# A change to a kernel

A Trainium2 kernel in raw Bass. Each change is traced through the code before it is run; then its result is given, and at the end why.

## The inputs

From the reference program:

~~~python
D_MODEL = 1024
BATCH = 1
SEQ = 1024
DEPTH = 1
DEC_BATCH = 8
DEC_SEQ = 1
PAST_LEN = 1024
PAGE_SIZE = 128
MIX_WIDTH = D_MODEL
HEAD_DIM = 64
CONV_A_WIDTH = MIX_WIDTH // 4
CONV_A_KERNEL = 31
H_DELTA = (3 * MIX_WIDTH) // (8 * HEAD_DIM)
H_FOX = (3 * MIX_WIDTH) // (8 * HEAD_DIM)
DELTA_WIDTH = H_DELTA * HEAD_DIM
FOX_WIDTH = H_FOX * HEAD_DIM
SHORT_CONV = 4
DELTA_CHUNK = 64
Q_BLOCK = 128
FORGET_BIAS_INIT = 2.0
D_FF = ((-(-8 * D_MODEL // 3) + 255) // 256) * 256
SPLITS = [
    CONV_A_WIDTH,
    2 * CONV_A_WIDTH,
    2 * CONV_A_WIDTH + 3 * DELTA_WIDTH,
    2 * CONV_A_WIDTH + 4 * DELTA_WIDTH,
    2 * CONV_A_WIDTH + 4 * DELTA_WIDTH + H_DELTA,
    2 * CONV_A_WIDTH + 4 * DELTA_WIDTH + 2 * H_DELTA,
    2 * CONV_A_WIDTH + 4 * DELTA_WIDTH + 2 * H_DELTA + 3 * FOX_WIDTH,
]
N_IN = SPLITS[-1] + H_FOX
kernel_name = 'hymba_conformer_gdn_fox_step'
~~~

The reference program's inputs, by name, type and shape:

~~~text
x_prompt: float32 [1, 1024, 1024]
x_sample: float32 [8, 1, 1024]
cache_k: float32 [1, 80, 128, 6, 64]
cache_v: float32 [1, 80, 128, 6, 64]
cache_logf: float32 [1, 80, 128, 6]
page_table: int32 [8, 8]
state_conv_a: float32 [1, 8, 30, 256]
state_conv_b: float32 [1, 8, 3, 1152]
state_delta: float32 [1, 8, 6, 64, 64]
w_in: float32 [1, 1024, 3218]
conv_a_w: float32 [1, 31, 256]
conv_a_b: float32 [1, 256]
ln_a_g: float32 [1, 256]
ln_a_b: float32 [1, 256]
conv_b_w: float32 [1, 4, 1152]
a_log: float32 [1, 6]
dt_bias: float32 [1, 6]
norm_b_g: float32 [1, 64]
f_bias: float32 [1, 6]
w_out: float32 [1, 1024, 1024]
g_pre_mix: float32 [1, 1024]
g_post_mix: float32 [1, 1024]
g_pre_ffn: float32 [1, 1024]
g_post_ffn: float32 [1, 1024]
w_gate: float32 [1, 1024, 2816]
w_up: float32 [1, 1024, 2816]
w_down: float32 [1, 2816, 1024]
~~~

## The kernel

This version passes the check below. Parts that the changes do not touch are left out, as marked.

~~~python
from contextlib import ExitStack
import concourse.bass as bass
import numpy as np
from concourse import mybir
F32 = mybir.dt.float32
F32R = mybir.dt.float32r
I32 = mybir.dt.int32
ALU = mybir.AluOpType
ACT = mybir.ActivationFunctionType
AX_X = mybir.AxisListType.X
P = 128
D = 1024
SEQ = 1024
NS = 8
T = SEQ + NS
KD = D // P
NG = 3
TG = T // NG
# ... lines 19 to 23 left out
DW = H * HD
CA = 256
KA = 31
KB = 4
DFF = 2816
NF = DFF // P
# ... lines 30 to 33 left out
COL_BETA = 2 * CA + 4 * DW
COL_QC = COL_BETA + 2 * H
COL_VC = COL_QC + 2 * DW
N_IN = COL_VC + DW + H
NV = DW + 3 * H
FIRST_TILES = COL_BETA // P
QC_TILES = 2 * DW // P
NPROJ = FIRST_TILES + QC_TILES
T_A, T_GATE, T_QB, T_KB, T_VB, T_Z, T_QC, T_KC = 0, 2, 4, 7, 10, 13, 16, 19
# ... lines 43 to 46 left out
G_PRE_MIX, G_POST_MIX, G_PRE_FFN, G_POST_FFN, CONV_A_B, LN_G, LN_B, CONV_A_W = 0, 8, 16, 24, 32, 34, 36, 38
# ... lines 48 to 52 left out
O_VTOK = O_CONST + 16640
O_PROJ = O_VTOK + 9 * NV * 4 + 24
O_H = O_PROJ + NPROJ * T * 4
O_W = O_H + 2 * KD * T * 4
O_END = 229344
COLS = KD * T * 4
# ... lines 59 to 66 left out
class Phase(ExitStack):
    def __init__(self, nc):
        super().__init__()
        self.nc, self.own = nc, []
# ... lines 71 to 75 left out
def semaphores(nc, ctx, *names):
    got = [nc.alloc_semaphore(n) for n in names]
    ctx.own.extend(got)
    return got
def constants(nc, m):
    off = O_CONST
# ... lines 82 to 92 left out
    m.ones = put("ones", [P, P])
# ... lines 94 to 99 left out
    m.cols_a = put("cols_a", [P, N_COLS_A])
# ... lines 101 to 108 left out
    at = nc.alloc_sbuf_tensor_at
# ... lines 110 to 114 left out
    off = O_FOX + 3 * NS * NPAGE * H * 4 + 288
# ... lines 116 to 140 left out
def load_and_transpose(nc, m):
    with Phase(nc) as ctx:
# ... lines 143 to 147 left out
        ps = ctx.enter_context(nc.psum_tensor("ps_xT", [P, 2, KD, P], F32))
        ps_cols = ctx.enter_context(nc.psum_tensor("ps_cols", [P, 512], F32))
        const_in, params_in, cols_done, x_turned, x_copied_even, x_spilled = semaphores(
            nc, ctx, "const_in", "params_in", "cols_done", "x_turned", "x_copied_even", "x_spilled")
        x_in = semaphores(nc, ctx, *[f"x_in{n}" for n in range(4)])
        cols_turned, x_copied_odd = semaphores(nc, ctx, "cols_turned", "x_copied_odd")
        x_copied = (x_copied_even, x_copied_odd)
        tiles = NC + 1
        with nc.Block() as block:
            @block.sync
            def _(sp):
                sp.dma_start(m.ident[:], m.tables[0]).then_inc(const_in, 16)
                for n in range(tiles):
                    if n >= 4:
                        sp.wait_ge(x_turned, n - 3)
                    if n < NC:
                        sp.dma_start(x_rows[:, n % 4], m.x_prompt[0, n * P:(n + 1) * P]).then_inc(x_in[n % 4], 16)
                    else:
                        sp.dma_start(x_rows[0:NS, n % 4], m.x_sample[:, 0]).then_inc(x_in[n % 4], 16)
                sp.wait_ge(x_copied_even, (tiles + 1) // 2)
                sp.wait_ge(x_copied_odd, tiles // 2)
                sp.dma_start(m.xT_dram, m.xT[:]).then_inc(x_spilled, 16)
                sp.wait_ge(x_spilled, 16)
            @block.scalar
            def _(act):
# ... lines 173 to 192 left out
                for n in range(1, tiles, 2):
                    act.wait_ge(x_turned, n + 1)
                    act.copy(m.xT[:, :, n * P:n * P + P], ps[:, 1]).then_inc(x_copied_odd, 1)
            @block.tensor
            def _(pe):
                pe.wait_ge(const_in, 10 * 16)
                for n in range(tiles):
                    rows = P if n < NC else NS
                    pe.wait_ge(x_in[n % 4], 16 * (n // 4 + 1))
                    if n >= 2:
                        pe.wait_ge(x_copied[n % 2], n // 2)
                    for k in range(KD):
                        last = pe.transpose(ps[:, n % 2, k, 0:rows], x_rows[0:rows, n % 4, k * P:(k + 1) * P],
                                            m.ident[0:rows, 0:rows])
                    last.then_inc(x_turned, 1)
                pe.wait_ge(params_in, 15 * 16)
                pe.transpose(ps_cols[:, 0:N_COLS_A], rows_a[:], m.ident[0:N_COLS_A, 0:N_COLS_A])
                pe.transpose(ps_cols[:, P:P + N_COLS_B], rows_b[:], m.ident[0:N_COLS_B, 0:N_COLS_B]).then_inc(
                    cols_turned, 1)
            @block.vector
            def _(dve):
                for n in range(0, tiles, 2):
                    w = P if n < NC else NS
                    dve.wait_ge(x_turned, n + 1)
                    dve.tensor_copy(m.xT[:, :, n * P:n * P + w], ps[:, 0, :, 0:w]).then_inc(x_copied_even, 1)
                for c, v in enumerate((RMS_EPS, LN_EPS, 1.0)):
                    dve.memset(m.eps[:, c:c + 1], v).then_inc(cols_done, 1)
                dve.wait_ge(cols_turned, 1)
                dve.tensor_copy(m.cols_a[:], ps_cols[:, 0:N_COLS_A]).then_inc(cols_done, 1)
                dve.tensor_copy(m.cols_b[:], ps_cols[:, P:P + N_COLS_B]).then_inc(cols_done, 1)
class Chain:
    def __init__(self, eng, sem):
        self.eng, self.sem, self.n = eng, sem, 0
# ... lines 226 to 242 left out
        last = pe.matmul(ps[:, g, t:t + TT], inv[:, c:c + 1].to_broadcast([TT, P]), m.ident[0:TT, 0:TT], start=True, stop=True)
    return last
def rms_norm(nc, m, tag, src, g, hi, lo, tmp_at):
    with Phase(nc) as ctx:
# ... lines 247 to 249 left out
        ps = ctx.enter_context(nc.psum_tensor(f"{tag}_ps", [P, NG, 512], F32))
        squared, summed, with_eps, rooted, inverted, spread, scaled, hi_done, lo_done, chain = semaphores(
            nc, ctx, *[f"{tag}_{n}" for n in ("squared", "summed", "with_eps", "rooted", "inverted", "spread",
                                              "scaled", "hi_done", "lo_done", "chain")])
        with nc.Block() as block:
            @block.scalar
            def _(act):
                for k in range(KD):
                    if k >= 2:
                        act.wait_ge(summed, k - 1)
                    act.activation(sq[:, k % 2], src[:, k], ACT.Square).then_inc(squared, 1)
                root(act, small, with_eps).then_inc(rooted, 1)
                for k in range(KD):
                    act.wait_ge(scaled, k + 1)
                    act.copy(hi[:, k], sq[:, k % 2]).then_inc(hi_done, 1)
            @block.tensor
            def _(pe):
                for k in range(KD):
                    pe.wait_ge(squared, k + 1)
                    for c in range(NT):
                        last = pe.matmul(ps_sum[:, c:c + 1], sq[:, k % 2, c * TT:(c + 1) * TT], m.ones[:, 0:1],
                                         start=(k == 0 and c == 0), stop=(k == KD - 1), skip_group_check=True)
                    last.then_inc(summed, 1)
                pe.wait_ge(inverted, 1)
                spread_tokens(pe, m, ps, small[:, 1]).then_inc(spread, 1)
            @block.vector
            def _(dve):
                step = Chain(dve, chain)
                dve.wait_ge(summed, KD)
                dve.tensor_scalar(small[:, 0], ps_sum[:, 0:NT], 1.0 / D, RMS_EPS, ALU.mult, ALU.add).then_inc(
# ... lines 280 to 282 left out
                def scale(k):
                    if k >= 2:
                        dve.wait_ge(lo_done, k - 1)
                    dve.scalar_tensor_tensor(
                        out=sq[:, k % 2].rearrange("p (g t) -> p g t", g=NG),
                        in0=src[:, k].rearrange("p (g t) -> p g t", g=NG), scalar=m.cols_a[:, g + k:g + k + 1],
                        in1=ps[:, :, 0:TG], op0=ALU.mult, op1=ALU.mult).then_inc(scaled, 1)
                scale(0)
                for k in range(KD):
                    if k + 1 < KD:
                        scale(k + 1)
                    dve.wait_ge(hi_done, k + 1)
                    dve.tensor_tensor(lo[:, k], sq[:, k % 2], hi[:, k].bitcast(F32), ALU.subtract).then_inc(lo_done, 1)
class WeightRing:
    def __init__(self, nc, ctx, tag, off):
        at = nc.alloc_sbuf_tensor_at
# ... lines 299 to 305 stand in the diff
        w_hi, w_lo_2_ahead, multiplied_2_ahead, copied_2_ahead = semaphores(
# ... lines 307 to 313 stand in the diff
                    with sp.Fori(0, tiles // 2) as i:
                        for s in range(2):
                            sp.wait_ge(w_lo_2_ahead, i * 2 + (t0 + s + 1))
                            sp.dma_start(ring.raw[s][:], w.rearrange("(k p) n -> p k n", p=P)[
# ... lines 318 to 359 stand in the diff
        raw = at("wv_raw", [P, KD, NV], F32, offset=O_PROJ)
        w_hi = at("wv_hi", [P, KD, NV], F32R, offset=O_PROJ + KD * NV * 4)
        w_lo = at("wv_lo", [P, KD, NV], F32R, offset=O_PROJ + 2 * KD * NV * 4)
        ps = ctx.enter_context(nc.psum_tensor("ps_rows", [P, 4, 512], F32))
        w_in, hi_cut, lo_cut, multiplied, copied = semaphores(
            nc, ctx, "wv_in", "wv_hi_cut", "wv_lo_cut", "rows_multiplied", "rows_copied")
        w = m.w_in[0].rearrange("(k p) n -> p k n", p=P)
        cleared, = semaphores(nc, ctx, "rows_cleared")
        with nc.Block() as block:
            @block.gpsimd
            def _(pool):
                pool.memset(m.vtok[:, NC], 0.0).then_inc(cleared, 1)
            @block.sync
            def _(sp):
                for k in range(KD):
                    sp.dma_start(raw[:, k, 0:DW + H], w[:, k, COL_VC:N_IN]).then_inc(w_in, 16)
                sp.dma_start(raw[:, :, DW + H:NV], w[:, :, COL_BETA:COL_QC]).then_inc(w_in, 16)
            @block.scalar
            def _(act):
                act.wait_ge(w_in, 16 * (KD + 1))
                for k in range(KD):
                    act.copy(w_hi[:, k], raw[:, k]).then_inc(hi_cut, 1)
            @block.vector
            def _(dve):
                for k in range(KD):
                    dve.wait_ge(hi_cut, k + 1)
                    dve.tensor_tensor(w_lo[:, k], raw[:, k], w_hi[:, k].bitcast(F32), ALU.subtract).then_inc(lo_cut, 1)
                for c in range(NC + 1):
                    rows = P if c < NC else NS
                    dve.wait_ge(multiplied, c + 1)
                    if c == NC:
                        dve.wait_ge(cleared, 1)
                    dve.tensor_copy(m.vtok[0:rows, c], ps[0:rows, c % 4, 0:NV]).then_inc(copied, 1)
            @block.tensor
            def _(pe):
                for c in range(NC + 1):
                    rows = P if c < NC else NS
                    if c >= 4:
                        pe.wait_ge(copied, c - 3)
                    for k in range(KD):
                        if c == 0:
                            pe.wait_ge(lo_cut, k + 1)
                        for n, (a, b) in enumerate(((hi, w_hi), (lo, w_hi), (hi, w_lo))):
                            last = pe.matmul(ps[0:rows, c % 4, 0:NV], a[:, k, c * P:c * P + rows], b[:, k],
                                             start=(k == 0 and n == 0), stop=(k == KD - 1 and n == 2))
                    last.then_inc(multiplied, 1)
def convolve(nc, m):
# ... lines 407 to 414 stand in the diff
        sb_rows = at("cv_sb_rows", [NS * (KB - 1), 3 * DW], F32, offset=off + 2048)
        sa = at("cv_sa", [P, 2, NS, KA - 1], F32, offset=off + 6656)
        sb = at("cv_sb", [P, 9, NS, KB - 1], F32, offset=off + 8576)
        tap_a = at("cv_tap_a", [P, NS, KA - 1], F32, offset=off + 9440)
        part = at("cv_part", [P, NS], F32, offset=off + 10400)
        part_b = at("cv_part_b", [P, 9 * NS], F32, offset=off + 10432)
        tap_b = at("cv_tap_b", [P, 9, NS, KB - 1], F32, offset=off + 21344)
        a_rows = at("cv_a_rows", [KA - 1 + NS, CA], F32, offset=off + 10720)
        b_rows = at("cv_b_rows", [KB - 1 + NS, 3 * DW], F32, offset=off + 11744)
        k_rows = at("cv_k_rows", [P, 2, DW], F32, offset=off + 16384)
# ... lines 425 to 444 stand in the diff
        w_b = lambda j, tap, n=1: m.cols_b[:, 9 * tap + j:9 * (tap + n - 1) + j + 1:9]
        y_a = m.yT[:, 0:2]
        with nc.Block() as block:
            @block.sync
            def _(sp):
                for e in range(2):
                    sp.dma_start(sa_rows[:, e], m.state_conv_a[0, e * 4:(e + 1) * 4].rearrange(
                        "b w c -> (b w) c")).then_inc(states_in, 16)
                sp.dma_start(sb_rows[:], m.state_conv_b[0].rearrange("b w c -> (b w) c")).then_inc(states_in, 16)
                sp.dma_start(m.o_conv_a_s[0, :, 0:KA - 2], m.state_conv_a[0, :, 1:KA - 1]).then_inc(stored, 16)
                sp.dma_start(m.o_conv_b_s[0, :, 0:KB - 2], m.state_conv_b[0, :, 1:KB - 1]).then_inc(stored, 16)
                sp.wait_ge(b_rows_done, 1)
                sp.dma_start(m.o_conv_b_p[0, 0], b_rows[0:KB - 1]).then_inc(stored, 16)
                sp.dma_start(m.o_conv_b_s[0, :, KB - 2], b_rows[KB - 1:KB - 1 + NS]).then_inc(stored, 16)
                sp.wait_ge(a_rows_done, 1)
                sp.dma_start(m.o_conv_a_p[0, 0], a_rows[0:KA - 1]).then_inc(stored, 16)
                sp.dma_start(m.o_conv_a_s[0, :, KA - 2], a_rows[KA - 1:KA - 1 + NS]).then_inc(stored, 16)
# ... lines 462 to 475 left out
                sp.wait_ge(stored, 16 * 8)
            @block.tensor
            def _(pe):
                for j in range(9):
                    last = pe.transpose(ps_rows[0:11, j // 3, j % 3 * P:j % 3 * P + P],
                                        m.proj[:, T_QB + j, SEQ - KB + 1:T], m.ident[:])
                last.then_inc(b_turned, 1)
                pe.wait_ge(states_in, 48)
                for e in range(2):
                    for j in range(2):
                        pe.transpose(ps_state[:, 0, (2 * j + e) * 120:(2 * j + e + 1) * 120],
                                     sa_rows[:, e, j * P:(j + 1) * P], m.ident[0:120, 0:120])
                for j in range(9):
# ... lines 489 to 495 stand in the diff
                for c in range(NC + 1):
                    rows = P if c < NC else NS
                    if c >= 2:
                        pe.wait_ge(k_copied, c - 1)
                    for j in range(PAIRS):
                        last = pe.transpose(ps_k[0:rows, c % 2, j * P:(j + 1) * P],
                                            m.proj[:, T_KC + j, c * P:c * P + rows], m.ident[:])
# ... lines 503 to 512 left out
                for c in range(NT):
                    g, t = divmod(c * TT, TG)
                    last = pe.transpose(ps_rows[0:2 * H, g, t:t + TT], small[:, 1, c * 2 * H:(c + 1) * 2 * H],
                                        m.ident[0:TT, 0:TT])
                last.then_inc(b_inv_turned, 1)
                pe.wait_ge(b_inv_copied, 1)
                for j in range(6):
                    if j >= 1:
                        pe.wait_ge(b_normed, j)
                    for g in range(NG):
# ... lines 523 to 533 stand in the diff
                    pe.wait_ge(a_squared, j + 1)
                    for c in range(NT):
                        last = pe.matmul(ps_k[0:TT, 1, c:c + 1], acc[:, j, c * TT:(c + 1) * TT], m.ones[:, 0:1],
                                         start=(j == 0 and c == 0), stop=(j == 1), skip_group_check=True)
                last.then_inc(a_summed, 1)
                pe.wait_ge(a_inverted, 1)
                spread_tokens(pe, m, ps_rows, small_a[:, 1]).then_inc(a_spread, 1)
# ... lines 541 to 547 stand in the diff
                last.then_inc(b_rows_done, 1)
# ... lines 549 to 556 stand in the diff
                    rows = P if c < NC else NS
                    act.wait_ge(k_turned, c + 1)
                    if c >= 2:
                        act.wait_ge(k_stored[c % 2], 16 * (c // 2))
                    act.copy(k_rows[0:rows, c % 2], ps_k[0:rows, c % 2, 0:DW]).then_inc(k_copied, 1)
                for j in range(3):
                    act.activation(m.proj[:, T_Z + j], m.proj[:, T_Z + j], ACT.Silu).then_inc(z_silu, 1)
                with act.Fori(0, 3) as i:
                    for s in range(3):
                        act.wait_ge(b_conv, i * 15 + 5 * (s + 1))
                        act.activation(m.proj[:, bass.ds(i * 3 + (T_QB + s), 1), :].rearrange("p a t -> p (a t)"),
                                       acc[:, s], ACT.Silu).then_inc(b_silu_3_ahead, 1)
                for j in range(6):
# ... lines 570 to 573 left out
                    act.activation(acc[:, j % 3], m.proj[:, T_QB + j], ACT.Square).then_inc(b_squared, 1)
# ... lines 575 to 577 left out
                act.copy(grouped(acc[0:2 * H, 0]), ps_rows[0:2 * H, :, 0:TG]).then_inc(b_inv_copied, 1)
                for j in range(2):
                    act.wait_ge(a_centred, j + 1)
                    act.activation(acc[:, j], y_a[:, j], ACT.Square).then_inc(a_squared, 1)
                root(act, small_a, a_eps).then_inc(a_rooted, 1)
                for j in range(2):
                    act.wait_ge(a_scaled, j + 1)
                    act.activation(y_a[:, j], y_a[:, j], ACT.Silu, scale=m.cols_a[:, LN_G + j:LN_G + j + 1],
# ... lines 586 to 592 stand in the diff
                                               max_val=NPHYS - 1)
                        pool.dma_start(m.fs_logf[:, b, g], m.cache_logf[0, bass.ds(page, 1)].rearrange(
                            "a t h -> (a t) h")).then_inc(m.logf_in, 16)
# ... lines 596 to 603 stand in the diff
                        [P, NS, KA - 1]), ALU.mult))
# ... lines 605 to 612 stand in the diff
                step(last)
                step(dve.tensor_reduce(part_b[:], tap_b[:].rearrange("p j b w -> p (j b) w"), AX_X, ALU.add))
                dve.wait_ge(b_turned, 1)
                with dve.Fori(0, 3) as i:
                    for s in range(3):
                        tile = m.proj[:, bass.ds(i * 3 + (T_QB + s), 1), :].rearrange("p a t -> p (a t)")
                        w = lambda tap: m.cols_b[:, bass.ds(i * 3 + (9 * tap + s), 1)]
                        dve.wait_ge(b_silu_3_ahead, i * 3 + (s + 1))
                        dve.tensor_scalar(acc[:, s, 0:T], tile, w(3), None, ALU.mult).then_inc(b_conv, 1)
                        for n, tap in enumerate((2, 1, 0)):
                            dve.wait_ge(b_conv, i * 15 + (s * 5 + n + 1))
                            dve.scalar_tensor_tensor(out=acc[:, s, n + 1:SEQ], in0=tile[:, 0:SEQ - n - 1],
                                                     scalar=w(tap), in1=acc[:, s, n + 1:SEQ],
# ... lines 626 to 643 stand in the diff
                for j in range(6):
                    dve.wait_ge(b_spread, j + 1)
                    tile = grouped(m.proj[:, T_QB + j])
                    dve.scalar_tensor_tensor(out=tile, in0=tile, scalar=SCALE if j < 3 else 1.0,
                                             in1=ps_rows[:, :, 0:TG], op0=ALU.mult, op1=ALU.mult).then_inc(b_normed, 1)
# ... lines 649 to 655 stand in the diff
                inverse_root(dve, step, small_a, a_rooted).then_inc(a_inverted, 1)
                dve.wait_ge(a_spread, 1)
                for j in range(2):
                    dve.tensor_tensor(grouped(y_a[:, j]), grouped(y_a[:, j]), ps_rows[:, :, 0:TG],
                                      ALU.mult).then_inc(a_scaled, 1)
def gates(nc, m):
    with Phase(nc) as ctx:
        off = O_H + KD * T * 4
        at = nc.alloc_sbuf_tensor_at
# ... lines 665 to 671 left out
        args, exps, ones, logs, chain, stored, done = semaphores(
            nc, ctx, "gt_args", "gt_exps", "gt_ones", "gt_logs", "gt_chain", "gt_stored", "gt_done")
        spread = lambda v: v.unsqueeze(1).broadcast_to([P, n, H])
        raw = m.vtok[:, :, DW:NV]
# ... lines 676 to 680 left out
        turned, rows_done, own_done, own_spread, later_summed, biased = semaphores(
            nc, ctx, *["gt_" + t for t in ("turned", "rows_done", "own_done", "own_spread", "later_summed", "biased")])
        flat = lambda t: t.rearrange("p b g h -> p (b g h)")
        with nc.Block() as block:
            @block.sync
            def _(sp):
                sp.wait_ge(done, 1)
                sp.dma_start(m.o_f_p[0, 0].rearrange("(c p) h -> p c h", p=P), m.gates[:, 0:NC, 0:H]).then_inc(
                    stored, 16)
                sp.dma_start(m.o_f_s[0, :, 0], m.gates[0:NS, NC, 0:H]).then_inc(stored, 16)
                sp.wait_ge(stored, 32)
            @block.tensor
            def _(pe):
# ... lines 694 to 701 left out
                pe.matmul(ps_bias[:, 0:NS * NPAGE * H], m.ones[:], flat(later[:]), start=False, stop=True).then_inc(
# ... lines 703 to 710 left out
            def _(act):
                act.activation(rate[:], m.rows6[:, H:2 * H], ACT.Exp).then_inc(exps, 1)
                act.activation(b[:], raw[:, :, H:2 * H], ACT.Exp, scale=-1.0).then_inc(exps, 1)
                act.wait_ge(args, 1)
                act.activation(e[:], w[:], ACT.Exp, scale=-1.0).then_inc(exps, 1)
                act.wait_ge(ones, 1)
# ... lines 717 to 719 left out
                act.copy(k_rows[:], ps_k[0:NS, 0:DW]).then_inc(rows_done, 1)
                act.copy(m.fs_v_cols[:].rearrange("p m b -> p (m b)"), ps_v[:, 0:PAIRS * NS]).then_inc(rows_done, 1)
# ... lines 722 to 726 left out
            def _(dve):
# ... lines 728 to 736 left out
                dve.sem_inc(ones, 1)
# ... lines 738 to 753 left out
                dve.tensor_tensor(own[:], own[:], m.gates[0:NS, NC, 0:H], ALU.subtract).then_inc(own_done, 1)
                dve.memset(later[:, :, NPAGE - 1], 0.0).then_inc(later_summed, 1)
                dve.wait_ge(m.logf_in, 16 * NS * NPAGE)
                for g in reversed(range(NPAGE - 1)):
                    dve.wait_ge(later_summed, NPAGE - 1 - g)
                    dve.tensor_tensor(later[:, :, g], later[:, :, g + 1], m.fs_logf[:, :, g + 1], ALU.add).then_inc(
                        later_summed, 1)
def delta_rule(nc, m):
    with Phase(nc) as ctx:
        off = O_H + KD * T * 4
# ... lines 764 to 790 left out
        ps = ctx.enter_context(nc.psum_tensor("dl_ps", [P, 8, 512], F32))
# ... lines 792 to 802 left out
        (staged, gate_staged, cum_ready, exp_ready, beta_ready, prod_ready, diff_done, decay_done, q_exp_done,
         beta_used, lower_done, qk_done, lower_turned, t_init, tt_init, kv_turned_1, rhs_done, x_done, y_done,
         tt_done, t_done, w_done, neg_w_done, v_done, v_copied, q_decayed_1, o_done, o_copied_2, s_done,
         s_updated_1, chain, s_zero, final_stored, cums_copied, sequence_set, q_spread, q_used, scored) = semaphores(nc, ctx, *["dl_" + n for n in names])
        with nc.Block() as block:
            @block.sync
            def _(sp):
                load_pages(sp, m, m.cache_k, 0, m.fs_keys, m.keys_in)
                load_pages(sp, m, m.cache_v, 0, m.fs_values[0], m.values_in[0])
                for b in range(1, NS + 1):
                    sp.wait_ge(scored, b)
                    if b < NS:
                        load_pages(sp, m, m.cache_k, b, m.fs_keys, m.keys_in)
                load_pages(sp, m, m.cache_v, 1, m.fs_values[1], m.values_in[1])
                sp.wait_ge(s_updated_1, NC + 1)
                for e in range(2):
                    sp.dma_start(m.o_delta_p[0, 0].rearrange("(m e) k v -> e k m v", e=2)[e],
                                 m.state[half(e)]).then_inc(final_stored, 16)
                sp.wait_ge(final_stored, 32)
# ... lines 822 to 1029 left out
        off = O_H + KD * T * 4
        at = nc.alloc_sbuf_tensor_at
# ... lines 1032 to 1057 left out
        ps = ctx.enter_context(nc.psum_tensor("ds_ps", [P, 8, 512], F32))
# ... lines 1059 to 1079 left out
            def _(sp):
                for e in range(2):
                    for i in range(PAIRS):
                        sp.dma_start(state[half(e), :, i], m.state_delta[0, :, 2 * i + e].rearrange(
                            "b k v -> k b v")).then_inc(states_in, 16)
                sp.wait_ge(x_chain, 5)
                for e in range(2):
                    for i in range(PAIRS):
                        sp.dma_start(m.o_delta_s[0, :, 2 * i + e].rearrange("b k v -> k b v"),
                                     state[half(e), :, i]).then_inc(stored, 16)
                sp.wait_ge(stored, 96)
# ... lines 1091 to 1244 left out
        off = O_H + KD * T * 4
# ... lines 1246 to 1253 left out
        before = put("before", [P, NC, H])
# ... lines 1255 to 1297 left out
            def _(sp):
                for b in range(EARLY, NS):
                    load_pages(sp, m, m.cache_v, b, m.fs_values[b], m.values_in[EARLY])
            @block.gpsimd
            def _(pool):
                pool.wait_ge(neg_c_done, 1)
                with pool.Fori(0, PAIRS) as j:
                    pool.wait_ge(pair_done_1, j + 1)
                    pool.tensor_copy(neg_c2[:], neg_c[:, bass.ds(j * 2, 2)]).then_inc(bias_staged, 1)
# ... lines 1307 to 1463 left out
            def _(act):
                for k in range(KD):
                    act.copy(hi[:, k], src[:, k]).then_inc(hi_cut, 1)
            @block.vector
            def _(dve):
                for k in range(KD):
                    dve.wait_ge(hi_cut, k + 1)
                    dve.tensor_tensor(lo[:, k], src[:, k], hi[:, k].bitcast(F32), ALU.subtract).then_inc(lo_cut, 1)
def add_normed(nc, m, tag, src, g, base, tmp_at, spill=None, rows_out=None):
    with Phase(nc) as ctx:
# ... lines 1474 to 1477 left out
        ps = ctx.enter_context(nc.psum_tensor(f"{tag}_ps", [P, NG, 512], F32))
        ps_rows = ctx.enter_context(nc.psum_tensor(f"{tag}_ps_rows", [P, 2, 2, 512], F32))
# ... lines 1480 to 1485 left out
        grouped = lambda t: t.rearrange("p (g t) -> p g t", g=NG)
# ... lines 1487 to 1504 left out
            def _(act):
                for k in range(KD):
                    if k >= 2:
                        act.wait_ge(summed, k - 1)
                    act.activation(sq[:, k % 2], src[:, k], ACT.Square).then_inc(squared, 1)
                root(act, small, with_eps).then_inc(rooted, 1)
                if spill is None:
                    for c in range(1, NC + 1, 2):
                        act.wait_ge(rows_turned, c + 1)
                        if c >= 2:
                            act.wait_ge(rows_stored[1], 16 * (c // 2))
                        act.copy(rows[:, 1].rearrange("p (a n) -> p a n", a=2), ps_rows[:, 1]).then_inc(copied_act, 1)
# ... lines 1517 to 1561 left out
def feed_forward(nc, m, hi, lo, acc):
    with Phase(nc) as ctx:
        off = O_FFN
        at = nc.alloc_sbuf_tensor_at
# ... lines 1566 to 1573 left out
        raw = [put(f"raw{s}", [P, KD, P]) for s in range(2)]
        w_hi = [put(f"w_hi{s}", [P, KD, P], F32R) for s in range(2)]
# ... lines 1576 to 1579 left out
        h_hi = [put(f"h_hi{s}", [P, T], F32R) for s in range(2)]
        h_lo = [put(f"h_lo{s}", [P, T], F32R) for s in range(2)]
# ... lines 1582 to 1585 left out
        (w_hi_cut, w_lo_cut, d_hi_cut, d_lo_cut, multiplied, gated, hidden, hid_hi, hid_lo, down_done, down_added,
         cleared) = semaphores(
             nc, ctx, *["ff_" + n for n in ("w_hi_cut", "w_lo_cut", "d_hi_cut", "d_lo_cut", "multiplied", "gated",
                                            "hidden", "hid_hi", "hid_lo", "down_done", "down_added", "cleared")])
        w_in = semaphores(nc, ctx, "ff_w_in0", "ff_w_in1")
        d_in = semaphores(nc, ctx, "ff_d_in0", "ff_d_in1")
        pairs = NF // 2
# ... lines 1593 to 1601 left out
        with nc.Block() as block:
            @block.sync
            def _(sp):
                def load(i, t, first_use):
                    if not first_use:
                        sp.wait_ge(w_lo_cut, i * 4 + (t - 1))
                    sp.dma_start(raw[t % 2][:], weights[t % 2][:, :, bass.ds(i * (2 * P) + t // 2 * P, P)]).then_inc(
                        w_in[t % 2], 16)
                def body(i, first, last):
                    load(i, 2, False)
                    load(i, 3, False)
                    for f in range(2):
                        if not first:
                            sp.wait_ge(d_lo_cut, i * 2)
                        sp.dma_start(d_raw[f][:], m.w_down[0, bass.ds(i * (2 * P) + f * P, P)]).then_inc(d_in[f], 16)
# ... lines 1617 to 1623 left out
            def _(act):
                def cut(i, t, first_use=False):
                    act.wait_ge(w_in[t % 2], i * 32 + (t // 2 + 1) * 16)
                    if not first_use:
                        act.wait_ge(multiplied, i * 4 + (t - 1))
                    act.copy(w_hi[t % 2][:], raw[t % 2][:]).then_inc(w_hi_cut, 1)
                def silu(i, f, first=False):
# ... lines 1631 to 1633 left out
                    act.activation(hid[:].rearrange("p (g t) -> p g t", g=NG), ps_w[0][:, :, 0:TG], ACT.Silu).then_inc(
                        gated, 1)
                def cut_hidden(i, f):
                    act.wait_ge(hidden, i * 2 + (f + 1))
                    act.copy(h_hi[f][:], hid[:]).then_inc(hid_hi, 1)
                def body(i, first, last):
# ... lines 1640 to 1642 left out
                    for f in range(2):
# ... lines 1644 to 1646 left out
                        act.copy(d_hi[f][:], d_raw[f][:]).then_inc(d_hi_cut, 1)
# ... lines 1648 to 1656 left out
            def _(dve):
                def cut(i, t):
                    dve.wait_ge(w_hi_cut, i * 4 + (t + 1))
                    dve.tensor_tensor(w_lo[t % 2][:], raw[t % 2][:], w_hi[t % 2][:].bitcast(F32),
                                      ALU.subtract).then_inc(w_lo_cut, 1)
                def hidden_tile(i, f):
                    dve.wait_ge(gated, i * 2 + (f + 1))
                    dve.wait_ge(multiplied, i * 4 + (2 * f + 2))
                    group = hid[:].rearrange("p (g t) -> p g t", g=NG)
                    dve.tensor_tensor(group, group, ps_w[1][:, :, 0:TG], ALU.mult).then_inc(hidden, 1)
                    dve.wait_ge(hid_hi, i * 2 + (f + 1))
                    dve.tensor_tensor(h_lo[f][:], hid[:], h_hi[f][:].bitcast(F32), ALU.subtract).then_inc(hid_lo, 1)
                def add_down(i):
                    for u, (n, g) in enumerate(units):
                        dve.wait_ge(down_done, i * U + (u + 1))
                        part = acc[:, n, g * TG:(g + 1) * TG]
                        dve.tensor_tensor(part, part, ps_d[u % 2][:, 0:TG], ALU.add).then_inc(down_added, 1)
                def body(i, first, last):
# ... lines 1675 to 1678 left out
                    for f in range(2):
                        dve.wait_ge(d_hi_cut, i * 2 + (f + 1))
                        dve.tensor_tensor(d_lo[f][:], d_raw[f][:], d_hi[f][:].bitcast(F32), ALU.subtract).then_inc(
# ... lines 1682 to 1693 left out
            def _(pe):
                def gate_up(i, t, first_use=False):
                    pe.wait_ge(w_lo_cut, i * 4 + (t + 1))
                    if not first_use:
                        pe.wait_ge((gated, hidden)[t % 2], i * 2 + t // 2)
# ... lines 1699 to 1729 left out
                down(pairs - 1, False)
def program(nc, m):
    at = nc.alloc_sbuf_tensor_at
# ... lines 1733 to 1735 left out
    m.vtok = at("vtok", [P, NC + 1, NV], F32, offset=O_VTOK)
    fox_sample_tensors(nc, m)
    load_and_transpose(nc, m)
    h_hi = at("h_hi", [P, KD, T], F32R, offset=O_H)
    h_lo = at("h_lo", [P, KD, T], F32R, offset=O_H + COLS)
# ... lines 1741 to 1747 stand in the diff
    delta_rule(nc, m)
    samples(nc, m)
    fox_prompt(nc, m)
    y_hi = at("y_hi", [P, KD, T], F32R, offset=O_PROJ)
    y_lo = at("y_lo", [P, KD, T], F32R, offset=O_PROJ + COLS)
    split(nc, m, m.yT, y_hi, y_lo)
    mix = at("mix", [P, KD, T], F32, offset=O_H)
    project(nc, m, "out", m.w_out[0], ((0, KD),), y_hi, y_lo, mix)
    x1 = at("x1", [P, KD, T], F32, offset=O_H + COLS)
    add_normed(nc, m, "mid", mix, G_POST_MIX, x1, O_PROJ, spill=m.x1_dram)
# ... lines 1758 to 1764 left out
def tables():
    i = np.arange(P)
    row, col = i[:, None], i[None, :]
# ... lines 1768 to 1822 left out
~~~

## The check

Each version is built for the chip and then run in the instruction-level simulator with its race detector on. The run must end, and the outputs must be finite and agree with the reference within bounds. A version can fail by a data race, a semaphore race, a deadlock, NaN or inf, wrong values, a read of memory that it has not written, or a refusal by the build. The simulator fills memory that was never written with NaN and refuses most reads of bytes that still belong to an earlier tile. The race detector takes semaphore waits and drains, with what follows from them, as order. Queue order serves between TensorE's matmuls and transposes, except in the row-tile case below; on another engine it does not order a compute instruction's write after an earlier compute instruction's read, whatever the distance. It also counts as data races, when nothing orders them, two engines on one PSUM bank and 32-partition quadrant, reads included; two matmuls from different row tiles of one tiling mode into one bank and quadrant; and two Pool instructions in which different Q7 cores both read or both write the same 16 partitions, the cores being counted from each operand's start partition. A wait on an engine's compute instruction covers its earlier compute instructions. Most reads of SBUF or PSUM bytes last written under another tensor's name are refused, padding included.

## Change 1, to the kernel above

~~~diff
--- before.py
+++ after.py
@@ -299,7 +299,48 @@
         self.raw = [at(f"{tag}_raw{s}", [P, KD, P], F32, offset=off + s * 4096) for s in range(2)]
         self.hi = [at(f"{tag}_whi{s}", [P, KD, P], F32R, offset=off + 8192 + s * 4096) for s in range(2)]
         self.lo = [at(f"{tag}_wlo{s}", [P, KD, P], F32R, offset=off + 16384 + s * 4096) for s in range(2)]
-def project(nc, m, tag, w, spans, hi, lo, out):
+class Taps:
+    PAIRS_OF_INPUTS = 2
+    FIRST_LOOP = 3
+    PER_TILE = 3
+    def __init__(self, nc, m, ctx):
+        self.m = m
+        self.a_val, self.gate = m.proj[:, T_A:T_A + 2], m.proj[:, T_GATE:T_GATE + 2]
+        self.pad = nc.alloc_sbuf_tensor_at("tp_pad", [P, 2, KA - 1 + SEQ], F32, offset=O_PROJ + T_QC * T * 4)
+        self.gated, self.u_done, self.zeroed, self.padded, self.a_conv = semaphores(
+            nc, ctx, "tp_gated", "tp_u_done", "tp_zeroed", "tp_padded", "tp_a_conv")
+        self.end_loop = self.FIRST_LOOP + (KA - 1) // (2 * self.PER_TILE)
+        assert (KA - 1) % (2 * self.PER_TILE) == 0 and 2 * self.end_loop <= T_QC
+    def w(self, j, tap):
+        c = CONV_A_W + 2 * tap + j
+        return self.m.cols_a[:, c:c + 1]
+    def scalar(self, act):
+        act.activation(self.gate, self.gate, ACT.Sigmoid).then_inc(self.gated, 1)
+        act.wait_ge(self.u_done, 1)
+        act.copy(self.pad[:, :, KA - 1:], self.a_val[:, :, 0:SEQ]).then_inc(self.padded, 1)
+    def gpsimd(self, pool):
+        pool.memset(self.pad[:, :, 0:KA - 1], 0.0).then_inc(self.zeroed, 1)
+    def multiply(self, dve):
+        dve.wait_ge(self.gated, 1)
+        dve.tensor_tensor(self.a_val, self.a_val, self.gate, ALU.mult).then_inc(self.u_done, 1)
+    def first(self, dve):
+        dve.wait_ge(self.zeroed, 1)
+        dve.wait_ge(self.padded, 1)
+        for j in range(2):
+            dve.tensor_scalar(self.gate[:, j, 0:SEQ], self.pad[:, j, 0:SEQ], self.w(j, 0),
+                              self.m.cols_a[:, CONV_A_B + j:CONV_A_B + j + 1], ALU.mult, ALU.add).then_inc(
+                                  self.a_conv, 1)
+    def some(self, dve, i, s):
+        for n in range(self.PER_TILE):
+            tap = lambda scale, more: i * (2 * self.PER_TILE * scale) + (
+                (s * self.PER_TILE + n + 1 - 2 * self.PER_TILE * self.FIRST_LOOP) * scale + more)
+            for j in range(2):
+                dve.wait_ge(self.a_conv, tap(2, j - 1))
+                dve.scalar_tensor_tensor(
+                    out=self.gate[:, j, 0:SEQ], in0=self.pad[:, j, bass.ds(tap(1, 0), SEQ)],
+                    scalar=self.m.cols_a[:, bass.ds(tap(2, CONV_A_W + j), 1)], in1=self.gate[:, j, 0:SEQ],
+                    op0=ALU.mult, op1=ALU.add).then_inc(self.a_conv, 1)
+def project(nc, m, tag, w, spans, hi, lo, out, with_taps=False):
     with Phase(nc) as ctx:
         ring = WeightRing(nc, ctx, tag, O_W)
         ps = [ctx.enter_context(nc.psum_tensor(f"{tag}_ps{s}", [P, NG, 512], F32)) for s in range(2)]
@@ -307,7 +348,13 @@
             nc, ctx, *[f"{tag}_{n}" for n in ("w_hi", "w_lo_2_ahead", "multiplied_2_ahead", "copied_2_ahead")])
         w_in = semaphores(nc, ctx, f"{tag}_w_in0", f"{tag}_w_in1")
         firsts = [sum(n for _, n in spans[:i]) for i in range(len(spans))]
+        pairs = sum(n for _, n in spans) // 2
+        taps = Taps(nc, m, ctx) if with_taps else None
         with nc.Block() as block:
+            @block.gpsimd
+            def _(pool):
+                if taps:
+                    taps.gpsimd(pool)
             @block.sync
             def _(sp):
                 for (col, tiles), t0 in zip(spans, firsts):
@@ -318,42 +365,66 @@
                                 :, :, bass.ds(i * (2 * P) + (col + s * P), P)]).then_inc(w_in[s], 16)
             @block.scalar
             def _(act):
-                for (col, tiles), t0 in zip(spans, firsts):
-                    with act.Fori(0, tiles // 2) as i:
+                def cut(i, s):
+                    act.wait_ge(w_in[s], i * 16 + 16)
+                    act.wait_ge(multiplied_2_ahead, i * 2 + (s + 1))
+                    act.copy(ring.hi[s][:], ring.raw[s][:]).then_inc(w_hi, 1)
+                first = 0
+                if taps:
+                    first = Taps.FIRST_LOOP
+                    for i in range(first):
                         for s in range(2):
-                            act.wait_ge(w_in[s], i * 16 + (t0 // 2 + 1) * 16)
-                            act.wait_ge(multiplied_2_ahead, i * 2 + (t0 + s + 1))
-                            act.copy(ring.hi[s][:], ring.raw[s][:]).then_inc(w_hi, 1)
+                            cut(i, s)
+                    act.wait_ge(copied_2_ahead, 2 + 2 * Taps.PAIRS_OF_INPUTS)
+                    taps.scalar(act)
+                with act.Fori(first, pairs) as i:
+                    for s in range(2):
+                        cut(i, s)
             @block.vector
             def _(dve):
                 dve.sem_inc(w_lo_2_ahead, 2)
                 dve.sem_inc(copied_2_ahead, 2)
-                for (col, tiles), t0 in zip(spans, firsts):
-                    with dve.Fori(0, tiles // 2) as i:
-                        for s in range(2):
-                            dve.wait_ge(w_hi, i * 2 + (t0 + s + 1))
-                            dve.tensor_tensor(ring.lo[s][:], ring.raw[s][:], ring.hi[s][:].bitcast(F32),
-                                              ALU.subtract).then_inc(w_lo_2_ahead, 1)
-                        for s in range(2):
-                            dve.wait_ge(multiplied_2_ahead, i * 2 + (t0 + s + 3))
-                            dve.tensor_copy(out[:, bass.ds(i * 2 + (t0 + s), 1), :].rearrange(
-                                "p a (g t) -> p (a g) t", g=NG), ps[s][:, :, 0:TG]).then_inc(copied_2_ahead, 1)
+                def cut(i, s):
+                    dve.wait_ge(w_hi, i * 2 + (s + 1))
+                    dve.tensor_tensor(ring.lo[s % 2][:], ring.raw[s % 2][:], ring.hi[s % 2][:].bitcast(F32),
+                                      ALU.subtract).then_inc(w_lo_2_ahead, 1)
+                def copy(i, s):
+                    dve.wait_ge(multiplied_2_ahead, i * 2 + (s + 3))
+                    dve.tensor_copy(out[:, bass.ds(i * 2 + s, 1), :].rearrange("p a (g t) -> p (a g) t", g=NG),
+                                    ps[s][:, :, 0:TG]).then_inc(copied_2_ahead, 1)
+                def pair(i, between):
+                    for s in range(2):
+                        cut(i, s + 1)
+                        between(i, s)
+                        copy(i, s)
+                nothing = lambda i, s: None
+                cut(0, 0)
+                if taps:
+                    with dve.Fori(0, Taps.PAIRS_OF_INPUTS) as i:
+                        pair(i, nothing)
+                    pair(Taps.PAIRS_OF_INPUTS, lambda i, s: taps.first(dve) if s else taps.multiply(dve))
+                    with dve.Fori(Taps.FIRST_LOOP, taps.end_loop) as i:
+                        pair(i, lambda i, s: taps.some(dve, i, s))
+                with dve.Fori(taps.end_loop if taps else 0, pairs - 1) as i:
+                    pair(i, nothing)
+                cut(pairs - 1, 1)
+                copy(pairs - 1, 0)
+                copy(pairs - 1, 1)
             @block.tensor
             def _(pe):
                 pe.sem_inc(multiplied_2_ahead, 2)
-                for (col, tiles), t0 in zip(spans, firsts):
-                    with pe.Fori(0, tiles // 2) as i:
-                        for s in range(2):
-                            pe.wait_ge(w_lo_2_ahead, i * 2 + (t0 + s + 3))
-                            pe.wait_ge(copied_2_ahead, i * 2 + (t0 + s + 1))
-                            for k in range(KD):
-                                for n, (a, b) in enumerate(((ring.hi, hi), (ring.hi, lo), (ring.lo, hi))):
-                                    for g in range(NG):
-                                        last = pe.matmul(ps[s][:, g, 0:TG], a[s][:, k],
-                                                         b[:, k, g * TG:(g + 1) * TG],
-                                                         start=(k == 0 and n == 0),
-                                                         stop=(k == KD - 1 and n == 2))
-                            last.then_inc(multiplied_2_ahead, 1)
+                with pe.Fori(0, pairs) as i:
+                    for s in range(2):
+                        pe.wait_ge(w_lo_2_ahead, i * 2 + (s + 3))
+                        pe.wait_ge(copied_2_ahead, i * 2 + (s + 1))
+                        for k in range(KD):
+                            for n, (a, b) in enumerate(((ring.hi, hi), (ring.hi, lo), (ring.lo, hi))):
+                                for g in range(NG):
+                                    last = pe.matmul(ps[s][:, g, 0:TG], a[s][:, k],
+                                                     b[:, k, g * TG:(g + 1) * TG],
+                                                     start=(k == 0 and n == 0),
+                                                     stop=(k == KD - 1 and n == 2))
+                        last.then_inc(multiplied_2_ahead, 1)
 def project_rows(nc, m, hi, lo):
     with Phase(nc) as ctx:
         at = nc.alloc_sbuf_tensor_at
@@ -407,8 +478,6 @@
     with Phase(nc) as ctx:
         at = nc.alloc_sbuf_tensor_at
         off = O_H + KD * T * 4
-        pad = at("cv_pad", [P, 2, KA - 1 + SEQ], F32, offset=off)
-        off += (2 * (KA - 1 + SEQ) * 4 + 31) // 32 * 32
         acc = at("cv_acc", [P, 3, T], F32, offset=off)
         off += 3 * T * 4
         sa_rows = at("cv_sa_rows", [4 * (KA - 1), 2, CA], F32, offset=off)
@@ -425,20 +494,20 @@
         small = at("cv_small", [TT, 3, NT * 2 * H], F32, offset=off + 19456)
         small_a = at("cv_small_a", [TT, 3, NT], F32, offset=off + 21184)
         assert off + 22208 <= O_END
-        a_val, gate = m.proj[:, T_A:T_A + 2], m.proj[:, T_GATE:T_GATE + 2]
+        a_val, a_sum = m.proj[:, T_A:T_A + 2], m.proj[:, T_GATE:T_GATE + 2]
         ps_state = ctx.enter_context(nc.psum_tensor("cv_ps_state", [P, 2, 512], F32))
         ps_rows = ctx.enter_context(nc.psum_tensor("cv_ps_rows", [P, 3, 512], F32))
         ps_k = ctx.enter_context(nc.psum_tensor("cv_ps_k", [P, 2, 512], F32))
         ps_a = ctx.enter_context(nc.psum_tensor("cv_ps_a", [P, 512], F32))
-        names = ("states_in", "states_turned", "states_copied", "gated", "u_done", "padded", "a_conv", "a_turned",
+        names = ("states_in", "states_turned", "states_copied", "a_turned",
                  "a_rows_done", "b_turned", "b_rows_done", "k_turned", "k_copied", "b_conv", "b_silu_3_ahead", "b_squared",
                  "b_summed", "b_eps", "b_rooted", "b_inverted", "b_inv_turned", "b_inv_copied", "b_spread", "b_normed", "chain", "z_silu",
-                 "a_mean", "a_centred", "a_squared", "a_summed", "a_eps", "a_rooted", "a_inverted", "a_spread",
-                 "a_scaled", "zeroed", "stored")
-        (states_in, states_turned, states_copied, gated, u_done, padded, a_conv, a_turned, a_rows_done, b_turned,
+                 "a_samples", "a_mean", "a_centred", "a_squared", "a_summed", "a_eps", "a_rooted", "a_inverted", "a_spread",
+                 "a_scaled", "stored")
+        (states_in, states_turned, states_copied, a_turned, a_rows_done, b_turned,
          b_rows_done, k_turned, k_copied, b_conv, b_silu_3_ahead, b_squared, b_summed, b_eps, b_rooted, b_inverted, b_inv_turned, b_inv_copied, b_spread,
-         b_normed, chain, z_silu, a_mean, a_centred, a_squared, a_summed, a_eps, a_rooted, a_inverted,
-         a_spread, a_scaled, zeroed, stored) = semaphores(nc, ctx, *["cv_" + n for n in names])
+         b_normed, chain, z_silu, a_samples, a_mean, a_centred, a_squared, a_summed, a_eps, a_rooted, a_inverted,
+         a_spread, a_scaled, stored) = semaphores(nc, ctx, *["cv_" + n for n in names])
         k_stored = semaphores(nc, ctx, "cv_k_stored0", "cv_k_stored1")
         grouped = lambda x: x.rearrange("p (g t) -> p g t", g=NG)
         w_a = lambda j, tap, n=1: m.cols_a[:, CONV_A_W + 2 * tap + j:CONV_A_W + 2 * (tap + n - 1) + j + 1:2]
@@ -489,7 +558,6 @@
                     last = pe.transpose(ps_state[:, 1, j * 24:(j + 1) * 24], sb_rows[:, j * P:(j + 1) * P],
                                         m.ident[0:24, 0:24])
                 last.then_inc(states_turned, 1)
-                pe.wait_ge(u_done, 1)
                 for j in range(2):
                     last = pe.transpose(ps_a[0:KA - 1 + NS, j * P:(j + 1) * P], a_val[:, j, SEQ - KA + 1:T], m.ident[:])
                 last.then_inc(a_turned, 1)
@@ -523,11 +591,11 @@
                         last = pe.matmul(ps_rows[:, g, 0:TG], m.head_rows[:, j], acc[0:2 * H, 0, g * TG:(g + 1) * TG],
                                          start=True, stop=True)
                     last.then_inc(b_spread, 1)
-                pe.wait_ge(a_conv, 2 * KA)
+                pe.wait_ge(a_samples, 2)
                 pe.wait_ge(b_normed, 6)
                 for j in range(2):
                     for g in range(NG):
-                        last = pe.matmul(ps_rows[:, g, 0:TG], m.ones[:], y_a[:, j, g * TG:(g + 1) * TG],
+                        last = pe.matmul(ps_rows[:, g, 0:TG], m.ones[:], a_sum[:, j, g * TG:(g + 1) * TG],
                                          start=(j == 0), stop=(j == 1))
                 last.then_inc(a_mean, 1)
                 for j in range(2):
@@ -541,7 +609,6 @@
             @block.scalar
             def _(act):
                 act.sem_inc(b_silu_3_ahead, 3)
-                act.activation(gate, gate, ACT.Sigmoid).then_inc(gated, 1)
                 act.wait_ge(b_turned, 1)
                 for g in range(NG):
                     last = act.copy(b_rows[:, g * DW:(g + 1) * DW], ps_rows[0:11, g, 0:DW])
@@ -549,8 +616,6 @@
                 act.wait_ge(states_turned, 1)
                 act.copy(sa[:].rearrange("p j b w -> p (j b w)"), ps_state[:, 0, 0:480])
                 act.copy(sb[:].rearrange("p j b w -> p (j b w)"), ps_state[:, 1, 0:216]).then_inc(states_copied, 1)
-                act.wait_ge(u_done, 1)
-                act.copy(pad[:, :, KA - 1:], a_val[:, :, 0:SEQ]).then_inc(padded, 1)
                 act.wait_ge(a_turned, 1)
                 act.copy(a_rows[:], ps_a[0:KA - 1 + NS, 0:CA]).then_inc(a_rows_done, 1)
                 for c in range(NC + 1):
@@ -586,7 +651,6 @@
                                    bias=m.cols_a[:, LN_B + j:LN_B + j + 1])
             @block.gpsimd
             def _(pool):
-                pool.memset(pad[:, :, 0:KA - 1], 0.0).then_inc(zeroed, 1)
                 for b in range(NS):
                     for g in range(NPAGE):
                         page = pool.value_load(m.pages[0:1, b * NPAGE + g:b * NPAGE + g + 1], min_val=0,
@@ -596,8 +660,6 @@
             @block.vector
             def _(dve):
                 step = Chain(dve, chain)
-                dve.wait_ge(gated, 1)
-                dve.tensor_tensor(a_val, a_val, gate, ALU.mult).then_inc(u_done, 1)
                 dve.wait_ge(states_copied, 1)
                 for j in range(2):
                     step(dve.tensor_tensor(tap_a[:], sa[:, j], w_a(j, 0, KA - 1).unsqueeze(1).broadcast_to(
@@ -605,8 +667,8 @@
                     step(dve.tensor_reduce(part[:], tap_a[:], AX_X, ALU.add))
                     step(dve.scalar_tensor_tensor(out=part[:], in0=a_val[:, j, SEQ:T], scalar=w_a(j, KA - 1),
                                                   in1=part[:], op0=ALU.mult, op1=ALU.add))
-                    step(dve.tensor_scalar(y_a[:, j, SEQ:T], part[:], m.cols_a[:, CONV_A_B + j:CONV_A_B + j + 1],
-                                           None, ALU.add))
+                    dve.tensor_scalar(a_sum[:, j, SEQ:T], part[:], m.cols_a[:, CONV_A_B + j:CONV_A_B + j + 1],
+                                      None, ALU.add).then_inc(a_samples, 1)
                 for j in range(9):
                     last = dve.tensor_tensor(tap_b[:, j], sb[:, j], w_b(j, 0, KB - 1).unsqueeze(1).broadcast_to(
                         [P, NS, KB - 1]), ALU.mult)
@@ -626,18 +688,6 @@
                                                      op0=ALU.mult, op1=ALU.add).then_inc(b_conv, 1)
                         dve.tensor_tensor(acc[:, s, SEQ:T], acc[:, s, SEQ:T], part_b[:, bass.ds(i * 24 + s * 8, NS)],
                                           ALU.add).then_inc(b_conv, 1)
-                dve.wait_ge(zeroed, 1)
-                dve.wait_ge(padded, 1)
-                for j in range(2):
-                    dve.tensor_scalar(y_a[:, j, 0:SEQ], pad[:, j, 0:SEQ], w_a(j, 0),
-                                      m.cols_a[:, CONV_A_B + j:CONV_A_B + j + 1], ALU.mult, ALU.add).then_inc(a_conv, 1)
-                with dve.Fori(1, KA) as tap:
-                    for j in range(2):
-                        dve.wait_ge(a_conv, tap * 2 + (j - 1))
-                        dve.scalar_tensor_tensor(
-                            out=y_a[:, j, 0:SEQ], in0=pad[:, j, bass.ds(tap, SEQ)],
-                            scalar=m.cols_a[:, bass.ds(tap * 2 + (CONV_A_W + j), 1)], in1=y_a[:, j, 0:SEQ],
-                            op0=ALU.mult, op1=ALU.add).then_inc(a_conv, 1)
                 dve.wait_ge(b_summed, 6)
                 dve.tensor_scalar(small[:, 0], ps_k[0:TT, 0, 0:NT * 2 * H], 1e-6, None, ALU.add).then_inc(b_eps, 1)
                 inverse_root(dve, step, small, b_rooted).then_inc(b_inverted, 1)
@@ -649,7 +699,7 @@
                 dve.wait_ge(a_mean, 1)
                 for j in range(2):
                     dve.scalar_tensor_tensor(out=grouped(y_a[:, j]), in0=ps_rows[:, :, 0:TG], scalar=-1.0 / CA,
-                                             in1=grouped(y_a[:, j]), op0=ALU.mult, op1=ALU.add).then_inc(a_centred, 1)
+                                             in1=grouped(a_sum[:, j]), op0=ALU.mult, op1=ALU.add).then_inc(a_centred, 1)
                 dve.wait_ge(a_summed, 1)
                 dve.tensor_scalar(small_a[:, 0], ps_k[0:TT, 1, 0:NT], 1.0 / CA, LN_EPS, ALU.mult, ALU.add).then_inc(
                     a_eps, 1)
@@ -1741,7 +1791,8 @@
     rms_norm(nc, m, "pre", m.xT, G_PRE_MIX, h_hi, h_lo, O_W)
     project_rows(nc, m, h_hi, h_lo)
     m.proj = at("proj", [P, NPROJ, T], F32, offset=O_PROJ)
-    project(nc, m, "in", m.w_in[0], ((0, FIRST_TILES), (COL_QC, QC_TILES)), h_hi, h_lo, m.proj)
+    project(nc, m, "in", m.w_in[0], ((0, FIRST_TILES), (COL_QC, QC_TILES)), h_hi, h_lo, m.proj,
+            with_taps=True)
     m.yT = at("yT", [P, KD, T], F32, offset=O_H)
     convolve(nc, m)
     gates(nc, m)
~~~

### Trace

1. Hunks in order.
 - `Taps`: new `tp_pad` [P,2,1054] at `O_PROJ + T_QC * T * 4`; semaphores gated, u_done, zeroed, padded, a_conv. It works in `m.proj` tiles 0-3.
 - `project`, pool: optional memset of the pad.
 - `project`, scalar, vector, tensor: span loops become one run over `pairs`. The scalar engine takes 3 pairs before the tap work. On the vector engine each cut moves one tile ahead, and taps sit between a cut and a copy.
 - `convolve`: `cv_pad` is gone and `off` shrinks. gated, u_done, padded, a_conv and zeroed go, and `a_samples` comes. `a_sum` (tiles 2-3) replaces `y_a` as the convolution sum.
 - `program`: `with_taps=True` for "in".

2. Numbers. COL_BETA = 512 + 1536 = 2048, so FIRST_TILES = 16. QC_TILES = 6, NPROJ = 22 and pairs = 11 for "in"; pairs = 4 for "out". `end_loop` = 3 + 30/6 = 8, and the assert 2*8 <= 16 holds.

3. Do the merged waits still match tile n = 2i+s? The sync loop is unchanged: tile n waits w_lo >= n+1, which is the cut of n-2. In the scalar cut, w_in[s] >= 16(i+1) is that slot's (i+1)th load, and multiplied >= n+1 means tile n-2 was multiplied. PE waits w_lo >= n+3 (cut of n) and copied >= n+1 (copy of n-2). The vector copy waits multiplied >= n+3 (tile n). The counts close. Each w_in slot has one load in flight, since the next load waits for the cut.

4. Does the vector order deadlock? It is cut 0, then cut 1, copy 0, cut 2, copy 1, cut 3, and so on. Cut 2 needs the scalar cut of 2, which needs tile 0 multiplied; that needs only cut 0. The tail with i=10 is cut(10,1) = tile 21, then copies 20 and 21; tile 20 was cut by pair(9) with s+1 = 2. For "out", pairs 0-2 and the tail cover tiles 0-7. No cycle.

5. Tap entry. After tiles 0-5 the scalar engine waits copied >= 6, that is, tiles 0-3 copied by pairs 0 and 1. It then applies the sigmoid to tiles 2-3. In pair(2) the vector engine does cut 5, which needs the scalar cut of 5 and that comes before the tap work; then `dve.wait_ge(self.gated, 1)` and the product. The scalar engine waits u_done and copies into the pad, then goes on to tile 6. Vector cut(2,2) is tile 6, and `first` then waits zeroed and padded. No deadlock. The gate rewrite in `first` follows the product's gate read through u_done and padded. Values: a_val times sigmoid(gate), as before.

6. Tap indices. At i=3, s=0, n=0: tap(1,0) = 18 + (1-18) = 1, and the waits are a_conv >= 1 and >= 2, the two `first` results. Middle: i=5, s=0, n=0 gives tap 13, with waits 25 and 26. Last: i=7, s=1, n=2 gives 42 + (3+2+1-18) = 30, with waits 59 and 60 and final increments 61 and 62. Every tap 1-30 occurs once, and column CONV_A_W + 2*tap + j agrees with `w`. Pad slice 30:1054 ends exactly at the row's end.

7. Who else uses the pad's bytes? They start at tile 16. Its row has 1054*4 = 4216 bytes, so j=0 lies at 0-4215 and j=1 at 4216-8431. Tile 16 of `m.proj` covers 0-4127, tile 17 covers 4128-8255, and tile 18 starts at 8256. Copies of tiles 16-18 therefore overwrite the pad. The assert places them after the taps in program order only. The reads and the writes are both on the vector engine, so does a wait order them?

8. Vector order around the seam:
 - cut(7,2), tile 16;
 - taps 28, 29, 30 for both j;
 - copy(7,1), tile 15;
 - cut(8,1), tile 17;
 - copy(8,0), tile 16, writing pad bytes 0-4127.
Tap 30 with j=0 reads pad bytes 120-4215. The last tap instruction waits a_conv >= 60, which covers tap 29 with j=1 and nothing later. Nobody in `project` waits for 61 or 62.

9. What does copy(8,0) wait on? `dve.wait_ge(multiplied_2_ahead, i * 2 + (s + 3))` gives 19, tile 16's matmuls. PE starts tile 16 on w_lo >= 19, the increment of cut(7,2), and copied >= 17, the increment of copy(7,0). Both stand before taps 28-30 in the vector queue, so they cover only instructions before those taps. cut(8,1) waits w_hi >= 18, the scalar cut of tile 17. That follows multiplied >= 18 (tile 15) and the load of tile 17, which follows the cut of 15. Both sources are earlier too. copy(7,1) raises copied to 18, but PE consumes that for tile 17 only.
No path from tap 30, j=0, reaches copy(8,0). By the check's rule, queue order on this engine does not order a write after an earlier read at any distance. The Trainium skill's page on VectorE likewise says its DRAIN is a start-to-start gap and not a data-visibility fence. An explicit drain would close this, and none is printed between the two `Fori` loops.

10. Is the later overlap covered? copy(8,1) of tile 17 waits multiplied >= 20. PE tile 17 waits copied >= 18, by copy(7,1), which stands after tap 30. So tap 30's j=1 read is ordered before tile 17's write, and tile 18 comes later still. The hole is exactly tile 16 against tap 30, j=0, on bytes 120-4127.

11. `convolve`. Samples: `tensor_scalar` into `a_sum` no longer goes through `step`, and it reads `part`, which j=1's reduce rewrites. `Chain.step`'s body is left out. If, as its name and counter suggest, it waits for its own instruction, j=1's `tap_a` step precedes that reduce, and that wait covers the earlier `tensor_scalar`. PE waits `a_samples` 2 before the mean. The prompt part of `a_sum` comes from the previous block. Sample columns SEQ:T of tiles 2-3 still hold sigmoid values until `a_samples` rewrites them. `a_centred` reads `a_sum` and writes `y_a` under its own name; later steps read `y_a`. The removed waits on u_done, padded and gated leave with their increments. `off` only falls, so space is no concern.

12. Legality. The pad memset on Pool is in SBUF, and vector operands are SBUF float32 with [P,1] scalars. Dynamic slices follow the forms of the old tap loop. Tap reads see bytes written under `tp_pad`; tiles 16-18 are then fully rewritten as `proj` before `convolve`.

13. Weighing. Counts, tap indices, values and names close. One fault stands on every schedule: copy(8,0) rewrites pad bytes that tap 30, j=0, reads, with queue order alone between them. The forecast is a data race reported in the "in" projection. The remaining doubt is whether a loop boundary on the vector engine emits a drain that the printed code does not show.

Verdict before the run: it fails with a data race (chance of passing: 14 in 100).

### Result

The version failed with a data race.

~~~text
RaceCondition: Single-core race (core 0)
WRITE(proj_841) without proper synchronization with prior op READ(tp_pad_848) which is DVE instruction #143, but this WRITE is only synchronized with DVE instructions through #142.
Prior Instruction I-1201 : DVE TensorScalarPtr out=[dt.float32@proj_841_set+2064:[[22704, 128], [1, 1024]]] in=[dt.float32@tp_pad_848_set:R[DVE_tmp_1206][[2108, 128], [1, 1024]], dt.float32@cols_a_59_set:R[DVE_tmp_1212][[100, 128], [1, 1]], dt.float32@proj_841_set+2064:[[22704, 128], [1, 1024]]] op0=AluOpType.mult reverse0=False op1=AluOpType.add reverse1=False apply_transpose=False is_tensor_scalar_addr=False is_scalar_tensor_tensor=True is_tensor_tensor_scan=False negate_second_output=False  update:S[tp_a_conv]++1
Current Instruction I-1258 : DVE TensorCopy out=[dt.float32@proj_841_set:R[DVE_tmp_1263][[22704, 128], [1, 1032]]] in=[dt.float32@in_ps0_set:[[1536, 128], [512, 3], [1, 344]]]  update:S[in_copied_2_ahead]++1
~~~

## Trying a fix

Step 9 found this race: the READ of `tp_pad_848` in I-1201, DVE #143, is tap 30 with j=0; I-1258 is the `proj_841` copy of tile 16, synchronized through #142. `copy(8, 0)` needs a wait for `a_conv` past 60; once, after the tap loop, suffices.

~~~diff
--- before.py
+++ after.py
@@ -406,4 +406,5 @@
                     with dve.Fori(Taps.FIRST_LOOP, taps.end_loop) as i:
                         pair(i, lambda i, s: taps.some(dve, i, s))
+                    dve.wait_ge(taps.a_conv, 2 * KA)
                 with dve.Fori(taps.end_loop if taps else 0, pairs - 1) as i:
                     pair(i, nothing)
~~~

`first` raises `a_conv` by 2 and the thirty later taps by 60, so `2 * KA` = 62 is reached exactly and covers both reads of tap 30. All counted instructions stand earlier in the same queue, so no deadlock arises, and tiles 16 to 18 are copied later. The remaining risk is a fault in `convolve` that this race hid, chiefly the dropped `step` around `part`, which rests on the left-out body of `Chain`. Chance of passing: 90 in 100.

The patched version passed the check.

The pass confirms that the added wait orders tap 30 before the copy into tile 16 and that no other fault was hidden, the dropped `step` around `part` included, within this check; the patched version was not run on a chip. The patch cures the fault for the check. It orders slightly more than it must: `cut(8, 1)`, which does not touch the pad, now also waits for both last taps, while `copy(8, 0)` needs only 61.

## Why change 1 failed

The rule that decides is the check's: queue order on the vector engine does not order a write after an earlier read, at any distance. Before the change no such pair existed, since `cv_pad` lay in `convolve`'s own space at `O_H + KD * T * 4`, away from `m.proj`.

The chip very likely loses nothing (not run). The Trainium skill's page on VectorE measures a same-engine hazard that one intervening vector operation removed, and three stand between here. That measurement concerned a read after a write.

On a chip. Only the checker objects to this; by the code and the pages no harm to the result on a chip follows (not run).

The trace in hindsight. Steps 7 to 9 decided it, with the waits of 59 and 60 in step 6. Recounted and agreeing: 4128 bytes a tile, 4216 a pad row, the waits of 17, 18, 19 and 20, and `end_loop` 8. Step 10's limit of the hole to tile 16 holds; the patched version's wait covers both last taps.

Step 11's view of `Chain.step` rested on left-out lines and said so; the pass leaves no reported fault there. Step 13's doubt about a drain at the loop boundary is settled: the message found no ordering there.

To carry over. When a scratch buffer that an engine's compute instructions read is laid over output slots that compute instructions of the same queue fill later, on any engine but TensorE, find a semaphore wait or a drain that covers the last scratch read of those bytes before the first overlapping write. Waits through other engines count only if their source is that read or stands after it.
